# A change to a kernel

A Trainium2 kernel in raw Bass. Each change is traced through the code before it is run; then its result is given, and at the end why.

## The inputs

From the reference program:

~~~python
D_MODEL = 1024
BATCH = 1
SEQ = 512
DEPTH = 1
D_MIX = D_MODEL
GLA_WIDTH = D_MIX // 2
GLA_HEADS = 4
GLA_DV = GLA_WIDTH // GLA_HEADS
GLA_DK = GLA_DV // 2
GLA_KW = GLA_HEADS * GLA_DK
GLA_GATE_RANK = 16
GLA_TAU = 16.0
GLA_CHUNK = 64
ATT_WIDTH = D_MIX - GLA_WIDTH
ATT_HEADS = 8
ATT_HD = ATT_WIDTH // ATT_HEADS
ROT_DIM = ATT_HD // 4
ROPE_THETA = 500000.0
DILATED_PATTERNS = ((128, 1), (512, 4), (2048, 16))
ATT_BLOCK = 128
D_FF = 2816
EPS = 1e-6
IN_SIZES = (GLA_KW, GLA_KW, GLA_WIDTH, GLA_WIDTH, GLA_GATE_RANK, ATT_WIDTH, ATT_WIDTH, ATT_WIDTH)
D_IN = GLA_KW * 2 + GLA_WIDTH * 2 + GLA_GATE_RANK + ATT_WIDTH * 3
kernel_name = "hymba_gla_dilated_macaron_layer"
_drawn_inputs = setup_inputs
def setup_inputs(seed: int = 0) -> dict:
    key = jax.random.key(seed)
    ks = jax.random.split(key, 20)
    f32 = jnp.float32
    def nrm(k, shape, fan_in):
        return jax.random.normal(k, shape, f32) * (fan_in ** -0.5)
    def gain(k, shape):
        return 1.0 + 0.02 * jax.random.normal(k, shape, f32)
    x = jax.random.normal(ks[0], (BATCH, SEQ, D_MODEL), f32)
    positions = jnp.broadcast_to(jnp.arange(SEQ, dtype=jnp.int32)[None, :], (BATCH, SEQ))
    return {
        "x": x,
        "positions": positions,
        "ffn1_norm": gain(ks[1], (DEPTH, D_MODEL)),
        "ffn1_w1": nrm(ks[2], (DEPTH, D_MODEL, D_FF), D_MODEL),
        "ffn1_w3": nrm(ks[3], (DEPTH, D_MODEL, D_FF), D_MODEL),
        "ffn1_w2": nrm(ks[4], (DEPTH, D_FF, D_MODEL), D_FF),
        "mix_norm": gain(ks[5], (DEPTH, D_MODEL)),
        "w_in": nrm(ks[6], (DEPTH, D_MODEL, D_IN), D_MODEL),
        "gla_w_a2": nrm(ks[7], (DEPTH, GLA_GATE_RANK, GLA_KW), GLA_GATE_RANK),
        "gla_b_a": 0.01 * jax.random.normal(ks[8], (DEPTH, GLA_KW), f32),
        "gla_out_norm": gain(ks[9], (DEPTH, GLA_WIDTH)),
        "att_out_norm": gain(ks[10], (DEPTH, ATT_WIDTH)),
        "w_out": nrm(ks[11], (DEPTH, D_MIX, D_MODEL), D_MIX),
        "ffn2_norm": gain(ks[12], (DEPTH, D_MODEL)),
        "ffn2_w1": nrm(ks[13], (DEPTH, D_MODEL, D_FF), D_MODEL),
        "ffn2_w3": nrm(ks[14], (DEPTH, D_MODEL, D_FF), D_MODEL),
        "ffn2_w2": nrm(ks[15], (DEPTH, D_FF, D_MODEL), D_FF),
        "final_norm": gain(ks[16], (D_MODEL,)),
    }
def setup_inputs(seed=0):
    import zlib
    import numpy as np
    out = dict(_drawn_inputs(seed))
    spreads = {}
    factors = {'ffn1_norm': 4.655,
     'gla_b_a': 25.91,
     'gla_out_norm': 156.916,
     'att_out_norm': 87.273,
     'ffn2_norm': 25.359,
     'final_norm': 23.348}
    for name, (base, spread) in spreads.items():
        noise = np.random.default_rng([zlib.crc32(name.encode()), seed]).standard_normal(out[name].shape)
        drawn = base * np.exp(spread * noise) if base else spread * noise
        out[name] = __import__('jax').numpy.asarray(drawn.astype(out[name].dtype))
    for name, factor in factors.items():
        out[name] = (out[name] * factor).astype(out[name].dtype)
    return out
~~~

## The kernel

This version passes the check below. Parts that the changes do not touch are left out, as marked.

~~~python
import math
from contextlib import ExitStack
import numpy as np
import concourse.bass as bass
from concourse import mybir
F32 = mybir.dt.float32
F32R = mybir.dt.float32r
I32 = mybir.dt.int32
U32 = mybir.dt.uint32
ALU = mybir.AluOpType
ACT = mybir.ActivationFunctionType
P = 128
D = 1024
S = 512
KC = D // P
ST = S // P
D_FF = 2816
FT = D_FF // P
PARTS = ((0, 12), (12, 22))
GLA_W, GLA_H, GLA_DV, GLA_DK, GLA_KW, GLA_RANK, CHUNK = 512, 4, 128, 64, 256, 16, 64
ATT_W, ATT_H, HD, ROT = 512, 8, 64, 16
# ... lines 22 to 26 left out
T_GQ, T_GK, T_GR, T_AQ, T_AK, T_GA = 0, 2, 4, 8, 9, 16
UP_W, A_W, V_W = 2 * D, 2 * D, 4 * S
FFN_UNITS = FT + 2 * KC
FFN_TILES = 2 * FT + 2 * KC
MIX_UNITS = 4 + 2 + 2 + 4 + 4
GA_COLS = 32
MIX_TILES = 1 + 16 + 8 + 8
BANK_CREDIT = 4
LAST_KC = PARTS[1][1] - PARTS[1][0]
LAST_UNITS, STAIR = LAST_KC // 2, 4
WARM = 9
FIRST_SQUARES = 3
SEVEN = {(0, 0): (5, 6, 7, 8, 9, 10, 11), (0, 12): tuple(range(10)), (2, 0): tuple(range(4, 12)),
         (2, 12): tuple(range(10))}
# ... lines 41 to 47 stand in the diff
C_ID, C_ONE, C_FREQ, C_SGN, C_EPS = 0, 128, 256, 257, 258
N_CONST = 259
M_STRIP, M_TRI, M_SCAN = 0, 512, 1024
N_MASKS = 1536
# ... lines 52 to 54 left out
HALF = S // 2
PROB_BUFS = 3
MOVES = 16
MOVES_BEFORE = {2: range(0, 5), 3: range(5, 11), 4: range(11, MOVES)}
# ... lines 59 to 64 stand in the diff
PART_STEPS = (7, 8, 10, 11, 12, 13, 13, 14)
MAGIC = 1.5 * 2.0 ** 23
# ... lines 67 to 69 left out
def layer_program(nc, xw_dram, positions, gains_in, up1, down1, w_proj, w_ga, w_v, w_a2, w_o, up2, down2,
                  const_in, masks_in, final_gain, out):
    ctx = ExitStack()
    with ctx:
        def sb(name, shape, dt=F32, scope=ctx):
            return scope.enter_context(nc.sbuf_tensor(name, shape, dt))
        def sem(name):
            return ctx.enter_context(nc.semaphore(name))
# ... lines 78 to 108 left out
        w_hi = [sb(f"w_hi{j}", [P, UP_W], F32R) for j in range(2)]
        w_lo = [sb(f"w_lo{j}", [P, UP_W], F32R) for j in range(2)]
        x = sb("x", [P, KC, S + 2 * P])
        block_sums = sb("block_sums", [P, KC, 2 * P])
# ... lines 113 to 120 stand in the diff
        rstd = sb("rstd", [P, S])
        rstd_tok = sb("rstd_tok", [P, ST])
        nrm = sb("nrm", [P, 3, ST])
        sb("nrm_fill", [P, 8])
        sumsq = sb("sumsq", [P, S])
        square = sb("square", [P, S])
# ... lines 127 to 133 stand in the diff
            scope = ExitStack()
            gate = sb(f"gate{n}", [P, S], F32, scope)
            prod = sb(f"prod{n}", [P, S], F32, scope)
            above = ExitStack()
            sums = sb(f"tok_sums{n}", [P, PAIRS, 2, 4, S // 2], F32R, above)
# ... lines 139 to 145 left out
            return (*hidden_mem[n], gate, prod), token if n == 2 else None
        tok_sums = {}
        ffn_mem = {1: ffn_memory(1)[0]}
# ... lines 149 to 176 left out
        sq_gla = [projT[:, T_GK, :], projT[:, T_GK + 1, :], gt[0][0][:], gt[0][1][:]]
        ffn_mem[2], (x_tok, tok_sq, tok_ms, x_blocks) = ffn_memory(2)
# ... lines 179 to 185 stand in the diff
        warm_zero = sem("warm_zero")
        pos_landed = sem("pos_landed")
        w_in = [sem(f"w_in{j}") for j in range(2)]
# ... lines 189 to 196 left out
        two_blocks = [sem(f"two_blocks{j}") for j in range(2)]
        w_sums = sem("w_sums")
# ... lines 199 to 206 stand in the diff
        sums_ready = sem("sums_ready")
        w_round = sem("w_round")
# ... lines 209 to 222 left out
        tile_done = sem("tile_done")
        tile_out = sem("tile_out")
# ... lines 225 to 235 left out
        down_scaled = sem("down_scaled")
# ... lines 237 to 241 left out
        g_ready = sem("g_ready")
# ... lines 243 to 306 left out
        state_done = sem("state_done")
        og_done = sem("og_done")
# ... lines 309 to 315 stand in the diff
        T_MIX, T_FFN2 = FFN_TILES, FFN_TILES + MIX_TILES
        U_LAST = 2 * FFN_UNITS + MIX_UNITS - KC
        N_UNITS = U_LAST + LAST_UNITS
        T_LAST = 2 * FFN_TILES + MIX_TILES - KC
        def part_unit(layer, a):
            return (0 if layer == 0 else U_FFN2) + (a + KC if a else 0)
        sevens = sorted(part_unit(layer, a) + f for (layer, a), units in SEVEN.items() for f in units)
        first_half = [u + sum(v < u for v in sevens) for u in range(N_UNITS)]
        halves = [(u, side) for u in range(N_UNITS) for side in range(2 if u in sevens else 1)]
        def slot_of(u):
            return first_half[u] % 2
# ... lines 327 to 332 left out
        def by_half(tokens):
            return tokens.rearrange("p (a f) -> p a f", f=S // 2)
        def spare(lo, hi, step=1):
            return x[:, lo:hi:step, S:S + 2 * P]
        def sums_slot(s):
            return (s - sum(u < U_FFN2 for u in sevens)) % 2 if sevens[s] >= U_FFN2 else s % 2
        def sums_landed(s):
            return 32 * sum(sums_slot(r) == sums_slot(s) for r in range(s + 1))
        def sums_before(s):
            return [r for r in range(s) if sums_slot(r) == sums_slot(s)][-1:]
# ... lines 343 to 349 stand in the diff
            out = []
            for a, b in PARTS:
                out.append(("up", u0, t0, b - a, a))
                u0, t0 = u0 + b - a, t0 + 2 * (b - a)
                out.append(("down", u0, t0, KC, a))
                u0, t0 = u0 + KC, t0 + KC
# ... lines 356 to 368 left out
        def strips(s):
            out, at = [], 0
# ... lines 371 to 383 left out
        def unit_size(u):
            if u >= U_LAST:
                return UP_W
            for base in (0, U_FFN2):
                if base <= u < base + FFN_UNITS:
                    for kind, u0, _, n, a in ffn_phases(base, 0):
                        if u0 <= u < u0 + n:
                            return UP_W if kind == "up" else P * next(b - c for c, b in PARTS if c == a)
            return UP_W
        @block.sync
        def _(sp):
            def load(u, i, src):
                if u in sevens:
# ... lines 397 to 403 stand in the diff
                    sp.wait_ge(w_split, first_half[sevens[r]] + 2)
                if sums_slot(s):
                    sp.wait_ge(sums_ready, PAIRS * (1 if u < U_MIX else 2))
                for row, at in ((0, B22_AT), (4, B11_AT)):
                    sp.dma_start(block_sum(s, row, row + 2), src[:, at:at + QUAD].rearrange("p (a f) -> p a f", f=2 * P)
                                 ).then_inc(first_blocks_in[sums_slot(s)], 16)
            def up_phase(u0, n, source):
                if u0 == 0:
                    for m in range(KC):
                        sp.dma_start(x[:, m, :], xw_dram[m]).then_inc(xw_in[m] if m < KC - 1 else w_in[0], 16)
                    load(1, 0, source(1))
                    sp.dma_start(const[:], const_in).then_inc(const_landed, 16)
                    sp.dma_start(wa2[:], w_a2).then_inc(const_landed, 16)
                    sp.dma_start(pos_i[:], positions.partition_broadcast(P)).then_inc(pos_landed, 16)
# ... lines 418 to 436 left out
            sp.wait_ge(tile_out, BANK_CREDIT + FFN_TILES - KC)
            sp.dma_start(masks[:], masks_in).then_inc(masks_landed, 16)
            sp.dma_start(raw_ga[:].rearrange("p k c -> p (k c)"), w_ga).then_inc(ga_in, 16)
# ... lines 440 to 444 left out
            for n in range(2 * ST - 2):
                t, half = n // 2, n % 2
                cols = slice(half * S, half * S + S)
                sp.wait_ge(fin_done, n + 1)
# ... lines 449 to 500 left out
        def _(act):
# ... lines 502 to 512 left out
            def round_sums(u, side):
# ... lines 514 to 516 left out
                at = QUAD if side else 2 * QUAD
                nc.scalar.activation(hi[:, at:at + 2 * QUAD].rearrange("p (a f) -> p a f", f=2 * P),
                                     block_sum(s, 4 * side, 4 * side + 4), ACT.Copy).then_inc(w_round, 1)
            def round_half(m):
                u, side = halves[m]
# ... lines 522 to 538 left out
            def square_x(layer, m):
                act.wait_ge(sq_added, 9 * (layer - 1) + 1 + m)
                act.nop(nofuse=True)
                nc.scalar.activation(square[:], x[:, m, 0:S], ACT.Square).then_inc(sq_done, 1)
            def root(n):
                act.wait_ge(sums_out, n + 1)
                nc.scalar.activation(rstd[:], rstd[:], ACT.Sqrt).then_inc(root_done, 1)
            def round_squares(n):
# ... lines 547 to 550 left out
                nc.scalar.activation(sum_halves[n][0], sumsq[:], ACT.Copy).then_inc(sq_round, 1)
# ... lines 552 to 570 left out
            def round_pair(layer, p):
                act.wait_ge(sums_step, 3 * (PAIRS * (layer // 2) + p) + 3)
                nc.scalar.activation(tok_sums[1 + layer // 2][:, p, 0, :, :], spare(4, 8), ACT.Copy).then_inc(sums_round, 1)
            def ffn(layer, base, tbase, g_hi, gate, prod, next_gain):
                gb = FT * (layer // 2)
                for kind, u0, t0, n, a in ffn_phases(base, tbase):
                    def silu(f):
                        if u0 + f in sevens:
                            act.wait_ge(gate_scaled, sevens.index(u0 + f) + 1)
                        else:
                            act.wait_ge(tile_out, BANK_CREDIT + t0 + 2 * f + 1)
# ... lines 582 to 604 stand in the diff
                            seven = f < n and u0 + f in sevens
                            pairs, coming = made.get(f - 1, ()), made.get(f, ())
                            if u0 == 0 and f == 2:
                                silu(0)
                                split_next(1, 0, t0 + 4)
                                round_pair(0, 0)
                                round_g(0)
                            elif u0 == 0 and f == 1:
                                scale_pair(0, coming[0])
# ... lines 614 to 632 stand in the diff
                                if f < n:
                                    round_g(f - 1)
# ... lines 635 to 639 left out
                            if seven:
                                v, side = halves[first_half[u0 + f] + 2]
# ... lines 642 to 652 stand in the diff
                            act.wait_ge(tile_out, BANK_CREDIT + t0 + m + 1)
                            if layer == 0:
# ... lines 655 to 658 left out
                        split_next(u0 + j, i, t0 + m + 1)
                    if in_tokens(layer, kind, a):
                        continue
                    if kind == "up":
                        if a == 0:
# ... lines 664 to 674 left out
                            nc.scalar.activation(rstd[:], rstd[:], ACT.Exp, scale=-0.5).then_inc(rstd_done, 1)
# ... lines 676 to 680 left out
                    for j in range(2):
                        if j and layer == 0 and a:
                            nc.scalar.activation(wa2_hi[:], wa2[:], ACT.Copy).then_inc(wa2_round, 1)
                        down(n // 2 - 1, j)
            act.dma_start(gains[:].rearrange("p n a -> p (n a)"), gains_in).then_inc(gains_in_sem, 16)
            for m in range(KC):
                act.wait_ge(xw_in[m] if m < KC - 1 else w_in[0], 16)
                nc.scalar.activation(w_hi[0][:, first_cols(m)], x[:, m, S:S + 2 * P],
                                     ACT.Copy).then_inc(first_round if m < KC - 1 else w_round, 1)
# ... lines 690 to 692 left out
            def square_first(m):
                nc.scalar.activation(first_squares[m], x[:, m, 0:S], ACT.Square).then_inc(first_sq, 1)
# ... lines 695 to 896 left out
        def _(dve):
# ... lines 898 to 963 left out
            def mean_square(n, bank, width, out):
                dve.wait_ge(sums_done, n + 1)
                nc.vector.tensor_scalar(out, bank, 1.0 / width, EPS, ALU.mult, ALU.add).then_inc(sums_out, 1)
# ... lines 967 to 970 left out
            def sum_pair(layer, p):
                made = 3 * (PAIRS * (layer // 2) + p)
                dve.wait_ge(h_scaled, PAIRS * (layer // 2) + p + 1)
# ... lines 974 to 984 left out
            def low_pair(layer, p):
                sums = tok_sums[1 + layer // 2]
                dve.wait_ge(sums_round, PAIRS * (layer // 2) + p + 1)
                nc.vector.tensor_tensor(sums[:, p, 1, :, :], spare(4, 8), sums[:, p, 0, :, :].bitcast(F32),
                                        ALU.subtract).then_inc(sums_ready, 1)
            def ffn(layer, base, tbase, g_hi, g_lo, gate, prod, next_gain):
                gb = FT * (layer // 2)
                for kind, u0, t0, n, a in ffn_phases(base, tbase):
                    if in_tokens(layer, kind, a):
                        continue
                    def gate_of_eight(f):
                        t, bank = t0 + 2 * f, 4 if u0 + f == 0 else 2 * (f % 2)
                        dve.wait_ge(tile_done, t + 1)
                        nc.vector.tensor_tensor(gate[:], ps[bank][:], rstd[:], ALU.mult).then_inc(tile_out, 1)
                    def product_of_eight(f):
                        t, bank = t0 + 2 * f, 4 if u0 + f == 0 else 2 * (f % 2)
                        dve.wait_ge(tile_done, t + 2)
# ... lines 1002 to 1025 stand in the diff
                                                ALU.subtract).then_inc(g_ready, 1)
                        dve.wait_ge(g_ready, gb + a + f + 1)
                    def up_phase():
                        made = TOKEN_SUMS[layer] if a == 0 else {}
                        for f in range(n + 1):
                            seven = f < n and u0 + f in sevens
                            pairs = made.get(f - 1, ())
                            summed = False
                            if f:
                                if u0 + f - 1 in sevens:
# ... lines 1036 to 1054 left out
                                if seven:
                                    v, side = halves[first_half[u0 + f] + 2]
                                    summed = v in sevens and side == 0
# ... lines 1058 to 1065 left out
                            if seven:
                                m = first_half[u0 + f] + 2
                                if summed:
                                    low_half(m)
                                else:
                                    split_half(m)
                    def down(i, j):
                        m = 2 * i + j
                        dve.wait_ge(tile_done, t0 + m + 1)
                        dve.wait_ge(tile_out, BANK_CREDIT + t0 + m)
                        nc.vector.tensor_tensor(prod[:], ps[4 + j][:], rstd[:], ALU.mult).then_inc(down_scaled, 1)
                        dve.wait_ge(down_scaled, scaled_before + m + 1)
                        nc.vector.scalar_tensor_tensor(x[:, m, 0:S], prod[:], 0.5, x[:, m, 0:S],
                                                       ALU.mult, ALU.add).then_inc(tile_out, 1)
                        if a:
                            if layer == 0:
# ... lines 1082 to 1087 left out
                    if kind == "up":
# ... lines 1089 to 1112 left out
            nc.vector.memset(credit[:], 0.0).then_inc(tile_out, BANK_CREDIT)
            nc.vector.memset(rope_c[:, 0:P], 0.0).then_inc(warm_zero, 1)
# ... lines 1115 to 1462 left out
        def _(pe):
# ... lines 1464 to 1467 left out
            def tile_of(slot, w, bank, order=range(KC), wait=None, base=0, hidden_g=None, col_of=proj_col):
                m_hi, m_lo = hidden_g or (h_hi, h_lo)
                for pos, k in enumerate(order):
                    if wait is not None:
                        pe.wait_ge(wait, base + pos + 1)
                    col = col_of(w, k) if hidden_g is None else k * P
                    last = product(ps[bank][:], w_hi[slot][:, col:col + P], w_lo[slot][:, col:col + P],
                                   m_hi[:, k, :], m_lo[:, k, :], pos == 0, pos == len(order) - 1)
                last.then_inc(tile_done, 1)
            def channel_sums(n, bank):
# ... lines 1478 to 1481 left out
                nc.tensor.matmul(ps[bank][:], ones_r[:], low, start=False, stop=True).then_inc(sums_done, 1)
            def ffn(layer, base, tbase, g_hi, g_lo, gate, prod):
                gb, sums = FT * (layer // 2), tok_sums[1 + layer // 2]
                for kind, u0, t0, n, a in ffn_phases(base, tbase):
                    if in_tokens(layer, kind, a):
                        continue
                    def eight(f):
                        first = layer and a == 0 and f == 0
                        pe.wait_ge(w_split, split_count(u0 + f))
                        for w in range(2):
                            t = t0 + 2 * f + w
                            if not u0 + f == 2:
                                pe.wait_ge(tile_out, t + BANK_CREDIT - 3)
                            tile_of(slot_of(u0 + f), w, 2 * (f % 2) + w, wait=h_ready if first and w == 0 else None,
                                    base=8 * layer, col_of=up_col)
                            if first and w == 1:
                                pe.wait_ge(sq_added, 9 * layer)
                                pe.wait_ge(tile_out, BANK_CREDIT + t0)
# ... lines 1500 to 1518 stand in the diff
                            return lambda p: sums[:, p, :, j, :]
# ... lines 1520 to 1538 stand in the diff
                                pe.wait_ge(own, k + 1)
                            else:
                                pe.wait_ge(whole, 1)
                        for k in range(KC):
                            weights_ready(k, first_round, w_round)
                            pe.wait_ge(h_round, k + 1)
                            for w in range(2):
                                col = (2 * k + w) * P
                                nc.tensor.matmul(ps[4 + w][:], w_hi[0][:, col:col + P], h_hi[:, k, :],
# ... lines 1548 to 1550 left out
                            for w in range(2):
# ... lines 1552 to 1554 left out
                                last = nc.tensor.matmul(ps[4 + w][:], w_lo[0][:, col:col + P], h_hi[:, k, :],
                                                        start=False, stop=k == KC - 1)
                                if k == KC - 1:
                                    last.then_inc(tile_done, 1)
                    def late_low(slot, w, bank, rounded, split):
# ... lines 1560 to 1567 left out
                        for k in range(KC):
                            col = up_col(w, k)
                            last = nc.tensor.matmul(ps[bank][:], w_lo[slot][:, col:col + P], h_hi[:, k, :],
                                                    start=False, stop=k == KC - 1)
                        last.then_inc(tile_done, 1)
                    def second_unit():
                        late_low(1, 0, 2, lambda: pe.wait_ge(w_round, 2), lambda: pe.wait_ge(w_split, 2))
                        for k in range(KC):
                            col = up_col(1, k)
                            last = product(ps[3][:], w_hi[1][:, col:col + P], w_lo[1][:, col:col + P],
# ... lines 1578 to 1580 left out
                        last.then_inc(tile_done, 1)
                    def down(i, j, first=False):
                        t = t0 + 2 * i + j
                        pe.wait_ge(w_split, first_half[u0 + j] + 1 + 2 * i)
                        pe.wait_ge(tile_out, t + BANK_CREDIT - 1)
                        tile_of(slot_of(u0 + j), 0, 4 + j, order=range(parts[a]), wait=g_ready if first else None,
                                base=gb + a, hidden_g=(g_hi, g_lo))
                    if kind == "up":
                        if u0 == 0:
                            first_unit()
                            second_unit()
                        for f in range(2 if u0 == 0 else 0, n):
                            (seven if u0 + f in sevens else eight)(f)
                        continue
                    down(0, 0, first=True)
# ... lines 1596 to 1599 left out
            parts = {a: b - a for a, b in PARTS}
# ... lines 1601 to 1605 left out
            pe.wait_ge(tile_out, BANK_CREDIT + T_MIX - 1)
            tile_of(slot_of(U_MIX), 0, 0, wait=h_ready, base=8)
            pe.wait_ge(ga_scaled, 1)
            for k in range(KC):
                g = k % 4
                last = nc.tensor.matmul(ps[4][GA_COLS * g:GA_COLS * (g + 1), :], w_gate[:, k, :], x[:, k, 0:S],
                                        start=k < 4, stop=k >= 4)
            last.then_inc(tile_done, 1)
# ... lines 1614 to 1617 left out
            def project(unit, t, n_before):
                pe.wait_ge(w_split, split_count(U + unit))
                pe.wait_ge(tile_out, BANK_CREDIT + n_before + 1)
                for w in range(2):
                    tile_of(slot_of(U + unit), w, 2 * ((unit + 1) % 2) + w)
            def project_values(unit, half, banks, free):
                slot = slot_of(U + unit)
                pe.wait_ge(w_split, split_count(U + unit))
                for t in range(ST):
# ... lines 1627 to 1629 left out
                    for k in range(4):
                        c = 4 * half + k
                        cols = slice(k * S, (k + 1) * S)
                        last = product(ps[banks[t]][:], h_hi[:, c, tok], h_lo[:, c, tok],
# ... lines 1634 to 1638 left out
            def gla_scores(p, banks):
                for c in range(NCH):
                    tok = slice(c * CHUNK, (c + 1) * CHUNK)
                    out = slice(CHUNK * (c % 2), CHUNK * (c % 2) + CHUNK)
                    for e in range(2):
                        r = GLA_DK * e
                        last = nc.tensor.matmul(ps[banks[e]][out, tok], projT[r:r + GLA_DK, T_GK + p, tok],
# ... lines 1646 to 1829 left out
            def heads_part(m, p):
# ... lines 1831 to 1837 left out
                if p == 3:
                    ins.then_inc(tile_done, 1)
# ... lines 1840 to 1870 left out
            ffn(2, U_FFN2, T_FFN2, *ffn_mem[2])
            g_hi, g_lo = ffn_mem[2][0:2]
            def last_product(t, half, k):
# ... lines 1874 to 1887 stand in the diff
                    ins.then_inc(unit_done, 1)
            pe.wait_ge(w_split, split_count(U_LAST + LAST_UNITS - 2))
            pe.wait_ge(g_ready, 2 * FT)
            for t in range(2):
                for half in range(2):
                    for k in (LAST_KC - 4, LAST_KC - 3):
                        last_product(t, half, k)
            pe.wait_ge(w_split, split_count(U_LAST + LAST_UNITS - 1))
            for t in range(ST):
                for half in range(2):
                    for k in range(LAST_KC - (2 if t < 2 else 4), LAST_KC):
                        ins = last_product(t, half, k)
                    ins.then_inc(tile_done, 1)
def _constants():
# ... lines 1902 to 1907 left out
    masks = np.zeros((P, N_MASKS), np.float32)
    masks[:, M_STRIP:M_STRIP + S] = np.where(seen > 0, np.log(np.maximum(seen, 1)) / SCORE_SCALE, FAR)
    tri = (row[:, None] // CHUNK == row[None, :] // CHUNK) & (row[:, None] <= row[None, :])
    masks[:, M_TRI:M_TRI + S] = np.tile(tri, (1, ST))
# ... lines 1912 to 1914 left out
    c[:, C_FREQ] = np.where(dim < ROT, freq[dim % (ROT // 2)], 0.0)
    c[:, C_EPS] = EPS
    c[:, C_SGN] = np.where(dim < ROT // 2, -1.0, np.where(dim < ROT, 1.0, 0.0))
    return c, masks
def _blocks(w, width=P):
    k, n = w.shape
    return w.reshape(k // P, P, n // width, width).transpose(2, 1, 0, 3).reshape(n // width, P, k // P * width)
def kernel(x, positions, ffn1_norm, ffn1_w1, ffn1_w3, ffn1_w2, mix_norm, w_in, gla_w_a2, gla_b_a, gla_out_norm,
# ... lines 1923 to 1925 left out
    def col(v):
# ... lines 1927 to 1933 stand in the diff
    def pairs(b):
        n, p, w = b.shape
# ... lines 1936 to 1941 left out
    w = np.asarray(w_in)[0]
    up1, (d1a, d1b) = ffn(ffn1_w1, ffn1_w3, ffn1_w2)
    first = np.stack([_blocks(np.asarray(v)[0])[0].reshape(P, KC, P) for v in (ffn1_w1, ffn1_w3)])
    first = first.transpose(2, 1, 0, 3).reshape(KC, P, 2 * P)
# ... lines 1946 to 1948 left out
    arrays = {
# ... lines 1950 to 1959 left out
        "w_a2": np.tile(np.pad(np.asarray(gla_w_a2)[0], ((0, GA_COLS - GLA_RANK), (0, 0))), (P // GA_COLS, 1)),
# ... lines 1961 to 1974 left out
~~~

## The check

Each version is built for the chip and then run in the instruction-level simulator with its race detector on. The run must end, and the outputs must be finite and agree with the reference within bounds. A version can fail by a data race, a semaphore race, a deadlock, NaN or inf, wrong values, a read of memory that it has not written, or a refusal by the build. The simulator fills memory that was never written with NaN and refuses most reads of bytes that still belong to an earlier tile. The race detector takes semaphore waits and drains, with what follows from them, as order. Queue order serves between TensorE's matmuls and transposes, except in the row-tile case below; on another engine it does not order a compute instruction's write after an earlier compute instruction's read, whatever the distance. It also counts as data races, when nothing orders them, two engines on one PSUM bank and 32-partition quadrant, reads included; two matmuls from different row tiles of one tiling mode into one bank and quadrant; and two Pool instructions in which different Q7 cores both read or both write the same 16 partitions, the cores being counted from each operand's start partition. A wait on an engine's compute instruction covers its earlier compute instructions. Most reads of SBUF or PSUM bytes last written under another tensor's name are refused, padding included.

## Change 1, to the kernel above

~~~diff
--- before.py
+++ after.py
@@ -41,7 +41,7 @@
 TOKEN_SUMS = {0: {1: (1,), 2: (2, 3)}, 2: {0: (1,), 1: (2, 3)}}
 PAIRS = KC // 2
 QUAD = 4 * P
-B22_AT, B21_AT, B11_AT, B12_AT = 0, QUAD, 2 * QUAD, 3 * QUAD
+B21_AT, B22_AT, B11_AT, B12_AT = 0, QUAD, 2 * QUAD, 3 * QUAD
 UP_AT = {(0, 0): B11_AT, (0, 1): B12_AT, (1, 0): B21_AT, (1, 1): B22_AT}
 G_FFN1, G_MIX, G_FFN2, G_FINAL, G_GLA, G_ATT, G_BA = 0, 8, 16, 24, 32, 36, 40
 N_GAINS = 42
@@ -59,6 +59,7 @@
 SHARED_FROM = 8
 NORM = {0: 0, 2: 2}
 OUT_BANKS = (0, 1, 4, 5, 2, 3, 6, 7)
+LAST_BANKS = (4, 0, 1, 6, 2, 3, 5, 7)
 OUT_GROUP = 4
 TILE_STEPS = (0, 1, 2, 4, 5, 7)
 HEAD_STEPS = (0, 0, 1, 1, 2, 3, 4, 4, 5, 6)
@@ -113,8 +114,7 @@
         raw = [sb(f"raw{j}", [P, UP_W]) for j in range(2)]
         const = sb("const", [P, N_CONST])
         masks = sb("masks", [P, N_MASKS])
-        snap_gate = [masks[:, j * S:(j + 1) * S] for j in range(2)]
-        snap_up = masks[:, 2 * S:3 * S]
+        snap_up = [masks[:, j * S:(j + 1) * S] for j in range(2)]
         gains = sb("gains", [P, N_GAINS, 1])
         credit = sb("credit", [P, 1])
         wa2 = sb("wa2", [P, GLA_KW])
@@ -127,7 +127,7 @@
         rope_c = sb("rope_c", [P, S])
         rope_s = sb("rope_s", [P, S])
         ones_r = sb("ones_r", [P, P], F32R)
-        ang, turn, part = rope_c, snap_gate[0], snap_gate[1]
+        ang, turn, part = rope_c, snap_up[0], snap_up[1]
         ident = const[:, C_ID:C_ID + P]
         ones = const[:, C_ONE:C_ONE + P]
         def ffn_memory(n):
@@ -179,7 +179,8 @@
         spare_chunk = PARTS[0][1] - 1
         att_sum_halves = h_hi[:, 5, :], h_lo[:, 5, :]
         sum_halves = [(hidden_mem[n][0][:, spare_chunk, :], hidden_mem[n][1][:, spare_chunk, :]) for n in (1, 1, 2)]
-        ps = [ctx.enter_context(nc.psum_tensor(f"bank{b}", [P, S], F32)) for b in range(8)]
+        banks = ctx.enter_context(nc.psum_tensor("banks", [P, 8, S], F32))
+        ps = [banks[:, b, :] for b in range(8)]
         xw_in = [sem(f"xw_in{j}") for j in range(KC - 1)]
         gains_in_sem = sem("gains_landed")
         const_landed = sem("const_landed")
@@ -199,8 +200,13 @@
         seven_half = sem("seven_half")
         term_done = sem("term_done")
         snap_taken = sem("snap_taken")
+        gate_whole = sem("gate_whole")
         gate_scaled = sem("gate_scaled")
-        up_half = sem("up_half")
+        up_right = sem("up_right")
+        up_whole = sem("up_whole")
+        g_made = sem("g_made")
+        gate_minor = sem("gate_minor")
+        up_minor = sem("up_minor")
         h_scaled = sem("h_scaled")
         sums_step = sem("sums_step")
         sums_round = sem("sums_round")
@@ -309,7 +315,7 @@
         fin_done = sem("fin_done")
         stored = sem("stored")
         block = ctx.enter_context(nc.Block())
-        first_squares = [sumsq[:], square[:], rstd[:], ffn_mem[1][2][:], ffn_mem[1][3][:], rope_s[:], *snap_gate]
+        first_squares = [sumsq[:], square[:], rstd[:], ffn_mem[1][2][:], ffn_mem[1][3][:], rope_s[:], *snap_up]
         def first_cols(k):
             return slice(2 * k * P, 2 * (k + 1) * P)
         U_MIX, U_FFN2 = FFN_UNITS, FFN_UNITS + MIX_UNITS
@@ -343,7 +349,13 @@
         def block_sum(s, lo, hi):
             return spare(lo, hi) if sums_slot(s) else block_sums[:, lo:hi, :]
         def last_bank(t, half):
-            return ps[(4 + 2 * t + half) % 8]
+            return ps[LAST_BANKS[2 * t + half]]
+        def gates_of(f):
+            return banks[:, 2 * (f % 2):2 * (f % 2) + 2, :]
+        def left_up(f):
+            return ps[6 - f % 2]
+        def shared_term(f):
+            return ps[7][:, HALF * (f % 2):HALF * (f % 2) + HALF]
         def in_tokens(layer, kind, a):
             return layer == 2 and kind == "down" and a > 0
         def ffn_phases(u0, t0):
@@ -397,7 +409,8 @@
                     load_blocks(u, src)
                 if not (isinstance(i, int) and u + 2 * i < 2):
                     sp.wait_ge(w_split, split_count(u - 2) if isinstance(i, int) else first_half[u] - 1 + 2 * i)
-                sp.dma_start(raw[u % 2][:, 0:src.shape[-1]], src).then_inc(w_in[u % 2], 16)
+                lo = B22_AT if u in sevens else 0
+                sp.dma_start(raw[u % 2][:, lo:src.shape[-1]], src[:, lo:src.shape[-1]]).then_inc(w_in[u % 2], 16)
             def load_blocks(u, src):
                 s = sevens.index(u)
                 for r in sums_before(s):
@@ -582,23 +595,25 @@
                         nc.scalar.activation(gate[:], gate[:], ACT.Silu).then_inc(silu_done, 1)
                     def round_g(f):
                         if u0 + f in sevens:
-                            act.wait_ge(up_half, 2 * sevens.index(u0 + f) + 2)
+                            act.wait_ge(g_made, sevens.index(u0 + f) + 1)
                         act.wait_ge(tile_out, BANK_CREDIT + t0 + 2 * f + 2)
                         nc.scalar.activation(g_hi[:, f, :], prod[:], ACT.Copy).then_inc(g_round, 1)
                     def snap(f, term):
-                        s, bank = sevens.index(u0 + f), 2 * (f % 2)
-                        act.wait_ge(term_done, 4 * s + term + 1)
-                        if term == 0 and s >= 2:
-                            act.wait_ge(gate_scaled, s - 1)
-                        if term == 0 and layer == 0 and a:
+                        s = sevens.index(u0 + f)
+                        act.wait_ge(term_done, 3 * s + term + 1)
+                        if term == 2 and layer == 0 and a:
                             act.wait_ge(ang_sin, 2)
-                        if term == 1 and s:
-                            act.wait_ge(up_half, 2 * s - 1)
-                        where = (ps[bank + 1][:, 0:HALF], ps[bank][:, HALF:S], ps[bank + 1][:, 0:HALF],
-                                 ps[bank + 1][:, 0:HALF])[term]
-                        to = (snap_gate[s % 2][:, 0:HALF], snap_up[:, 0:HALF], snap_gate[s % 2][:, HALF:S],
-                              snap_up[:, HALF:S])[term]
-                        nc.scalar.activation(to, where, ACT.Copy).then_inc(snap_taken, 1)
+                        if term == 2 and s >= 2:
+                            act.wait_ge(up_right, s - 1)
+                        to = (gates_of(f)[:, 0, :], gates_of(f)[:, 1, :], snap_up[s % 2])[term]
+                        nc.scalar.activation(to, left_up(f), ACT.Copy).then_inc(snap_taken, 1)
+                    def copy_gate_minor(f):
+                        act.wait_ge(tile_done, t0 + 2 * f + 1)
+                        act.wait_ge(g_ready, gb + a + f)
+                        nc.scalar.activation(by_half(gate[:]), gates_of(f)[:, :, HALF:S], ACT.Copy).then_inc(gate_minor, 1)
+                    def copy_up_minor(f):
+                        act.wait_ge(tile_done, t0 + 2 * f + 2)
+                        nc.scalar.activation(prod[:, 0:HALF], left_up(f)[:, HALF:S], ACT.Copy).then_inc(up_minor, 1)
                     def up_phase():
                         made = TOKEN_SUMS[layer] if a == 0 else {}
                         for f in range(n + 1):
@@ -614,19 +629,25 @@
                                 continue
                             turning = seven and f and u0 + f - 1 not in sevens
                             if f:
-                                if not turning and (u0 + f - 1 not in sevens or f == n):
+                                before = u0 + f - 1 in sevens
+                                if before:
+                                    copy_gate_minor(f - 1)
+                                if before and f == n:
+                                    copy_up_minor(f - 1)
+                                if not turning and (not before or f == n):
                                     silu(f - 1)
                                 if f == n:
                                     round_g(f - 1)
                                 if not (u0 == 0 and f == 2):
                                     split_next(u0 + f - 1, 0, t0 + 2 * f)
+                                if before and f < n:
+                                    copy_up_minor(f - 1)
                             if seven:
                                 snap(f, 0)
                             if turning or f and u0 + f - 1 in sevens and f < n:
                                 silu(f - 1)
                             if seven:
                                 snap(f, 1)
-                                snap(f, 2)
                             if f:
                                 if pairs:
                                     round_pair(layer, pairs[0])
@@ -642,11 +663,11 @@
                                 act.wait_ge(seven_half, sevens.index(u0 + f) + 1)
                                 if v in sevens:
                                     round_raw(v, side)
-                                    snap(f, 3)
+                                    snap(f, 2)
                                     round_sums(v, side)
                                 else:
                                     split(v, 0, unit_size(v))
-                                    snap(f, 3)
+                                    snap(f, 2)
                     def down(i, j):
                         m = 2 * i + j
                         if a:
@@ -1002,24 +1023,32 @@
                         dve.wait_ge(silu_done, gb + a + f + 1)
                         nc.vector.tensor_tensor(prod[:], ps[bank + 1][:], gate[:], ALU.mult).then_inc(tile_out, 1)
                     def gate_of_seven(f):
-                        s, t, bank = sevens.index(u0 + f), t0 + 2 * f, 2 * (f % 2)
-                        dve.wait_ge(tile_done, t + 1)
-                        dve.wait_ge(snap_taken, 4 * s + 3)
-                        nc.vector.tensor_tensor(gate[:], ps[bank][:], snap_gate[s % 2], ALU.add).then_inc(tile_out, 1)
+                        s, t = sevens.index(u0 + f), t0 + 2 * f
+                        right = slice(HALF, S)
+                        dve.wait_ge(gate_minor, s + 1)
+                        nc.vector.tensor_tensor(by_half(gate[:]), gates_of(f)[:, :, 0:HALF], by_half(gate[:]),
+                                                ALU.add).then_inc(tile_out, 1)
                         dve.wait_ge(tile_out, BANK_CREDIT + t + 1)
+                        nc.vector.tensor_tensor(gate[:, right], gate[:, right], shared_term(f),
+                                                ALU.add).then_inc(gate_whole, 1)
+                        dve.wait_ge(gate_whole, s + 1)
                         nc.vector.tensor_tensor(gate[:], gate[:], rstd[:], ALU.mult).then_inc(gate_scaled, 1)
-                        dve.wait_ge(snap_taken, 4 * s + 4)
-                        nc.vector.tensor_tensor(prod[:, HALF:S], snap_up[:, 0:HALF], snap_up[:, HALF:S],
-                                                ALU.add).then_inc(up_half, 1)
+                        dve.wait_ge(snap_taken, 3 * s + 3)
+                        nc.vector.tensor_tensor(prod[:, right], snap_up[s % 2][:, 0:HALF], snap_up[s % 2][:, HALF:S],
+                                                ALU.add).then_inc(up_right, 1)
+                        dve.wait_ge(up_right, s + 1)
+                        nc.vector.tensor_tensor(prod[:, right], prod[:, right], shared_term(f),
+                                                ALU.add).then_inc(up_whole, 1)
                     def product_of_seven(f):
-                        s, t, bank = sevens.index(u0 + f), t0 + 2 * f, 2 * (f % 2)
+                        s, t = sevens.index(u0 + f), t0 + 2 * f
+                        dve.wait_ge(up_minor, s + 1)
+                        nc.vector.tensor_tensor(prod[:, 0:HALF], left_up(f)[:, 0:HALF], prod[:, 0:HALF],
+                                                ALU.add).then_inc(tile_out, 1)
                         dve.wait_ge(silu_done, gb + a + f + 1)
-                        dve.wait_ge(up_half, 2 * s + 1)
-                        nc.vector.scalar_tensor_tensor(prod[:, HALF:S], prod[:, HALF:S], -1.0, gate[:, HALF:S],
-                                                       ALU.mult, ALU.mult).then_inc(up_half, 1)
-                        dve.wait_ge(tile_done, t + 2)
-                        nc.vector.scalar_tensor_tensor(prod[:, 0:HALF], ps[bank + 1][:, 0:HALF], -1.0, gate[:, 0:HALF],
-                                                       ALU.mult, ALU.mult).then_inc(tile_out, 1)
+                        dve.wait_ge(up_whole, s + 1)
+                        dve.wait_ge(tile_out, BANK_CREDIT + t + 2)
+                        nc.vector.scalar_tensor_tensor(prod[:], prod[:], -1.0, gate[:],
+                                                       ALU.mult, ALU.mult).then_inc(g_made, 1)
                     def low_g(f):
                         dve.wait_ge(g_round, gb + a + f + 1)
                         nc.vector.tensor_tensor(g_lo[:, f, :], prod[:], g_hi[:, f, :].bitcast(F32),
@@ -1500,19 +1529,27 @@
                                 channel_sums(NORM[layer], 6)
                     def seven(f):
                         s, t, m = sevens.index(u0 + f), t0 + 2 * f, first_half[u0 + f]
-                        gates, ups = ps[2 * (f % 2)], ps[2 * (f % 2) + 1]
+                        gates, up_left = gates_of(f), left_up(f)
                         left, right = slice(0, HALF), slice(HALF, S)
-                        def term(out, side, at, tokens, start=False):
+                        def wide_term(out, side, at, tokens, start=False):
                             hi, lo = w_hi[(m + side) % 2], w_lo[(m + side) % 2]
                             for p in range(PAIRS):
                                 cols, both = slice(at + p * P, at + p * P + P), tokens(p)
-                                nc.tensor.matmul(out, hi[:, cols], both[:, 0, :], start=start and p == 0, stop=False,
+                                nc.tensor.matmul(by_half(out), hi[:, cols], both, start=start and p == 0, stop=False,
+                                                 skip_group_check=True)
+                                last = nc.tensor.matmul(out[:, left], lo[:, cols], both[:, 0, :], start=False,
+                                                        stop=p == PAIRS - 1, skip_group_check=True)
+                            return last
+                        def narrow_term(out, side, at, tokens):
+                            hi, lo = w_hi[(m + side) % 2], w_lo[(m + side) % 2]
+                            for p in range(PAIRS):
+                                cols, both = slice(at + p * P, at + p * P + P), tokens(p)
+                                nc.tensor.matmul(out, hi[:, cols], both[:, 0, :], start=p == 0, stop=False,
                                                  skip_group_check=True)
                                 nc.tensor.matmul(out, hi[:, cols], both[:, 1, :], start=False, stop=False,
                                                  skip_group_check=True)
-                                last = nc.tensor.matmul(out, lo[:, cols], both[:, 0, :], start=False, stop=p == PAIRS - 1,
-                                                        skip_group_check=True)
-                            return last
+                                nc.tensor.matmul(out, lo[:, cols], both[:, 0, :], start=False, stop=p == PAIRS - 1,
+                                                 skip_group_check=True)
                         def block(odd, half):
                             return lambda p: h_both[:, :, 2 * p + odd, half]
                         def summed(j):
@@ -1520,19 +1557,18 @@
                         pe.wait_ge(w_part, s + 1)
                         pe.wait_ge(tile_out, t + BANK_CREDIT - 2)
                         pe.wait_ge(sums_ready, PAIRS * (layer // 2 + 1))
-                        term(ups[:, left], 0, 0, block(0, left), start=True).then_inc(term_done, 1)
+                        wide_term(up_left, 0, 0, block(0, left), start=True).then_inc(term_done, 1)
                         pe.wait_ge(w_split, m + 1)
-                        term(gates[:, right], 0, 2 * QUAD, summed(0), start=True).then_inc(term_done, 1)
-                        pe.wait_ge(snap_taken, 4 * s + 1)
-                        term(ups[:, left], 0, 3 * QUAD, summed(1)).then_inc(term_done, 1)
-                        pe.wait_ge(snap_taken, 4 * s + 2)
-                        term(gates[:, left], 0, QUAD, block(1, left)).then_inc(seven_half, 1)
+                        narrow_term(shared_term(f), 0, 2 * QUAD, summed(0))
+                        pe.wait_ge(snap_taken, 3 * s + 1)
+                        wide_term(up_left, 0, 3 * QUAD, summed(1)).then_inc(term_done, 1)
+                        wide_term(gates[:, 0, :], 0, QUAD, block(1, left)).then_inc(seven_half, 1)
                         pe.wait_ge(w_split, m + 2)
-                        pe.wait_ge(snap_taken, 4 * s + 3)
-                        term(ups[:, left], 1, QUAD, summed(2)).then_inc(term_done, 1)
-                        term(gates[:, right], 1, 2 * QUAD, block(1, right)).then_inc(tile_done, 1)
-                        pe.wait_ge(snap_taken, 4 * s + 4)
-                        term(ups[:, left], 1, 0, summed(3)).then_inc(tile_done, 1)
+                        pe.wait_ge(snap_taken, 3 * s + 2)
+                        wide_term(up_left, 1, QUAD, summed(2)).then_inc(term_done, 1)
+                        wide_term(gates[:, 1, :], 1, 2 * QUAD, block(1, right)).then_inc(tile_done, 1)
+                        pe.wait_ge(snap_taken, 3 * s + 3)
+                        wide_term(up_left, 1, 0, summed(3)).then_inc(tile_done, 1)
                     def first_unit():
                         def weights_ready(k, own, whole):
                             if k < KC - 1:
@@ -1874,14 +1910,14 @@
                 tok, slot, col = slice(t * P, (t + 1) * P), slot_of(U_LAST + k // 2), k % 2 * D + half * S
                 return product(last_bank(t, half)[:], g_hi[:, k, tok], g_lo[:, k, tok], w_hi[slot][:, col:col + S],
                                w_lo[slot][:, col:col + S], k == 0, k == LAST_KC - 1)
-            pe.wait_ge(tile_out, BANK_CREDIT + T_LAST - 2 * LAST_KC)
+            pe.wait_ge(tile_out, BANK_CREDIT + T_LAST - 2)
             for k in range(LAST_KC - STAIR):
                 if k % 2 == 0:
                     pe.wait_ge(w_split, split_count(U_LAST + k // 2))
                 pe.wait_ge(g_ready, FT + PARTS[1][0] + k + 1)
                 for t in range(ST):
                     if k == 0 and t >= 2:
-                        pe.wait_ge(tile_out, BANK_CREDIT + T_LAST - 2 * (3 - t))
+                        pe.wait_ge(tile_out, BANK_CREDIT + T_LAST - 3 + t)
                     for half in range(2):
                         ins = last_product(t, half, k)
                 if k % 2:
@@ -1927,7 +1963,7 @@
         return np.asarray(v).reshape(-1, P).T
     def ffn(w1, w3, w2):
         gates, ups = (_blocks(np.asarray(v)[0]).reshape(FT, P, PAIRS, 2, P) for v in (w1, w3))
-        up = np.concatenate([ups[:, :, :, 1], ups[:, :, :, 0], gates[:, :, :, 0], gates[:, :, :, 1]], axis=2)
+        up = np.concatenate([ups[:, :, :, 0], ups[:, :, :, 1], gates[:, :, :, 0], gates[:, :, :, 1]], axis=2)
         up = up.reshape(FT, P, UP_W)
         w2 = np.asarray(w2)[0]
         return up, [_blocks(w2[a * P:b * P]) for a, b in PARTS]
~~~

### Trace

1. The hunks in order.
- Constants: `B21_AT`/`B22_AT` swap (0 and 512). `LAST_BANKS` is added.
- `snap_gate` and `snap_up` become a two-slot `snap_up` in `masks`; `part` and `first_squares` follow.
- PSUM: eight tensors become one `banks` [128, 8, 512]; `ps[b]` is a slice of it.
- Semaphores: `up_half` goes; `gate_whole`, `up_right`, `up_whole`, `g_made`, `gate_minor`, `up_minor` come.
- `last_bank` changes. New helpers: `gates_of` (banks 0,1 or 2,3), `left_up` (bank 6 or 5), `shared_term` (half of bank 7).
- SP: the raw load of a seven starts at `B22_AT`.
- ACT: `snap` has three terms, two written to PSUM; `copy_gate_minor` and `copy_up_minor` are new, and the `up_phase` order changes.
- DVE: `gate_of_seven` and `product_of_seven` are rewritten.
- PE: `wide_term` and `narrow_term` are added; the waits and the last-phase waits change.
- Host: `ups` even and odd blocks swap.

2. Weight layout. The host now puts even ups at 0 and odd ups at 512. `UP_AT` gives (1,0) → `B21_AT` = 0 and (1,1) → `B22_AT` = 512, so `up_col` agrees. Is raw[0:512], which sevens no longer load, needed? The seven products use A11, A12, A22 and four sums; A21 enters only through sums. The rounding lines are left out, so their offsets cannot be checked. Nothing printed reads that area for a seven.

3. Is an accumulation onto ACT-written PSUM safe? `snap(f,0)` writes `gates_of(f)[:, 0, :]`, then `wide_term(gates[:, 0, :], ...)` runs with start=False. The Trainium skill's PSUM page says ACT writes leave the written bits alone and a matmul adds only where the bit is set. In layer 0 the eights 0..4 wrote banks 0..3 over all 512 columns, and no printed FFN matmul clears these bits afterwards. In layer 2 eights 0..3 do the same before f=4. The bits are set, so the values add.

4. Left-up bank reuse. Unit f=7 uses bank 5, last used by f=5. PE waits `tile_out` >= t + 2 = 16 with t=14, so 12 tiles are out, tiles 0..11. Tile 11 is up(5), read by `product_of_seven(5)` after `up_minor`. ACT's snap of it precedes that through `snap_taken`, which PE waited on. Gate banks 2,3 of f=7 against f=5 close by the same count.

5. Phase entry. In part (0,12), f=0 uses bank 6, and f=1 uses bank 5, which the last down tile t0-1 used. f=1 waits for 4+t0, so tile t0-1 is out. `down(0,1)` after an up phase writes bank 5 and waits `tile_out` >= t0'+4, so all up tiles are out. Both hold.

6. ACT/DVE buffers. `copy_gate_minor(f)` overwrites `gate`; its last reader is the product of f-1. The wait `g_ready >= gb+a+f` means `low_g(f-1)` is complete, later on DVE than that product. `copy_up_minor` writes `prod[:, 0:HALF]` later on the same engine and inherits that wait. `up_right` writes the right half of `prod` after DVE's own `g_ready` wait, and its ACT reader `round_g` precedes `low_g` through `g_round`. `snap_up[s % 2]` is guarded by `up_right >= s-1`, the read of s-2.

7. Deadlock check at f=6 (s=1). PE needs snap counts 4, 5 and 6. ACT gives 4 and 5 in iteration 6, and 6 after `seven_half`. `copy_gate_minor(5)` at the top of iteration 6 waits tile_done 11, which needs only snaps 1..2 and the second half of unit 5. `copy_up_minor(5)` needs tile_done 12, after snap 3 from iteration 5. No printed wait closes a circle.

8. Bank 7. PE code of `seven(f)`:
`pe.wait_ge(w_part, s + 1)`, `pe.wait_ge(tile_out, t + BANK_CREDIT - 2)`, `sums_ready`, a wide term, `pe.wait_ge(w_split, m + 1)`, then `narrow_term(shared_term(f), ...)`.
DVE reads `shared_term(f)` twice, in the `gate_whole` and the `up_whole` instructions. Unit 5 uses columns 256:512 of bank 7 and unit 6 uses columns 0:256. The bytes differ, but bank and quadrants are the same. Can PE's write for unit 6 meet DVE's read for unit 5?

9. Numbers for unit 6: t=12, m=`first_half[6]`=7.
- `tile_out >= 14`: ten tiles out, 0..9, ending at up(4). Gate(5) is tile 10, and the bank 7 reads come after its increment on DVE, so this does not order them.
- `sums_ready >= 4`: the token sums, independent of unit 5's outputs.
- `w_split >= 8`: halves 0..7. Half 7 is `first_half[5] + 2`, which DVE produces at the end of iteration f=5 (`m = first_half[u0 + f] + 2`, then `low_half(m)` or `split_half(m)`).
- `gate_of_seven` belongs to the `if f:` branch testing `u0 + f - 1 in sevens`, so unit 5's gate falls in iteration 6. Its ACT feed `copy_gate_minor(5)` also stands in ACT iteration 6, after the rounding of half 7.
- So half 7 comes before the bank 7 reads, and `w_split` does not cover them.

10. Might another path help? `w_part` >= 2 has its increment in left-out lines; it signals a part of half 7, needed no later than `w_split` 8, so it sits with that split. PE's earlier wait `snap_taken >= 3` covers `snap(5,2)`, issued before `copy_gate_minor(5)`. PE never waits on `gate_whole`, `up_whole`, `gate_scaled` or `g_made`. No printed line orders the pair.

11. Is it near in time too? After tile_done 11, PE runs two wide terms and starts the narrow one. In that span ACT copies 512 columns and DVE runs a 512-column PSUM add, the shared add, the scale, the up-right add and the second shared add. The spans are of the same size, so an overlap is plausible. The PSUM page says a TensorE write against a VectorE read in one bank and quadrant collides even at disjoint columns, and the check counts it.

12. Last phase. Banks 4, 0, 1, 6 start at tile_out 4+T_LAST-2, so tiles through up(8) are out: banks 0, 1 and 6 are free and bank 4 is older. t=2 takes banks 2, 3 after gate(9). t=3 takes 5, 7 after up(9), whose increment follows `up_whole` on DVE. This closes.

13. Operands. `[P, 2, 256]` reads spanning two banks on ACT and DVE have one PSUM tensor input each; the writes are fp32. `by_half(out)` stays inside one bank.

14. Weighing. The bank 7 conflict between consecutive sevens recurs at each such pair and rests on printed PE waits; the placement of DVE's calls in left-out lines is inferred from the loop's tests. The raw offset question has no evidence against it. The forecast is a data race, first at units 5 and 6 of layer 0.

Verdict before the run: it fails with a data race (chance of passing: 14 in 100).

### Result

The version failed with a data race.

~~~text
PsumBankConflict: PSUM bank conflict (core 0): DVE READ(banks) and the earlier PE WRITE(banks) both use PSUM bank 7, partitions 0-31, and nothing orders them: the earlier instruction is PE instruction #331 and engine DVE is only synchronized with PE instructions through #303.
Prior Instruction I-4931 :  PE Matmult out=[dt.float32@banks_set+3584:[[4096, 128], [1, 256]]] in=[dt.float32r@tok_sums1_set+6144:[[8192, 128], [1, 256]], dt.float32r@w_lo1_set+1408:[[2048, 128], [1, 128]]] start_tensor_calc=False stop_tensor_calc=True tile_size=(128, 128) tile_position=(0, 0) 
Current Instruction I-2539 : DVE TensorTensor wait:S[tile_out]>=15 out=[dt.float32@gate1_set+256:[[512, 128], [1, 256]]] in=[dt.float32@gate1_set+256:[[512, 128], [1, 256]], dt.float32@banks_set+3840:[[4096, 128], [1, 256]]] op=AluOpType.add  update:S[gate_whole]++1
~~~

## Trying a fix

Steps 8 to 10 found it. PE #331 is unit 6's last `narrow_term` matmul (`banks`+3584); DVE reads unit 5's half (+3840) under `tile_out>=15`. PE must wait for `up_whole` of the previous seven, the last bank 7 read; `gate_whole` would leave that read open.

~~~diff
--- before.py
+++ after.py
@@ -1560,4 +1560,6 @@
                         wide_term(up_left, 0, 0, block(0, left), start=True).then_inc(term_done, 1)
                         pe.wait_ge(w_split, m + 1)
+                        if s:
+                            pe.wait_ge(up_whole, s)
                         narrow_term(shared_term(f), 0, 2 * QUAD, summed(0))
                         pe.wait_ge(snap_taken, 3 * s + 1)
~~~

For unit 6, `up_whole >= 1` puts both DVE reads of unit 5 before the bank 7 write; each later seven, across phases too, gets the same order. Those reads need only unit 5's tiles, its three snaps and `copy_gate_minor(5)`, so no printed wait closes a circle. Left-out DVE and ACT order could still deadlock, and the left-out raw offsets could hide wrong values. Chance of passing: 85 in 100.

The patched version passed the check.

The run confirms that PE's wait for `up_whole` orders the bank 7 accesses, and that the left-out ACT and DVE lines cause no deadlock or wrong values in the simulator; the patched version was not run on a chip. The patch cures the fault. It gives up overlap of `narrow_term`, and of the PE work queued behind it, with the previous seven's two shared reads; the packed halves of bank 7 stay.

## Why change 1 failed

The deciding rule is in the check and on the Trainium skill's PSUM page: two engines may not use one bank and quadrant at once, and disjoint columns do not help. Before the change, consecutive sevens had different bank pairs, `2 * (f % 2)` and the next, so PE's `tile_out` wait needed to cover only the seven two units back. A chip could meet this fault: that page measures errors and wrong reads for such an overlap.

The trace in hindsight. Steps 8 to 10 decided it, and they hold.

Step 3 is false in a count: "In layer 0 the eights 0..4 wrote banks 0..3". Unit 0 writes `ps[4 + w]`, banks 4 and 5; units 1 to 4 cover banks 0 to 3, so its conclusion stands.

Steps 9 and 10 placed DVE's calls and the `w_part` increment from left-out lines; the failing run confirmed that the order is missing. Step 11's overlap in time was an estimate. Step 2's raw offsets rest on left-out lines. The failing run does not settle them, but the patched version keeps that layout and passed, so no fault was hidden there that the check sees.

To carry over. When scratch terms of consecutive units are packed into column halves of one PSUM bank, check that the next unit's matmuls into that bank are ordered, by a wait or by what follows from other waits, after the previous unit's last ScalarE or VectorE access to it in the same quadrants, since disjoint columns give no protection.
